# A change to a kernel

A Trainium2 kernel in Tile. Each change is traced through the code before it is run; then its result is given, and at the end why.

## The inputs

From the reference program:

~~~python
D_MODEL = 1024
BATCH = 1
SEQ = 512
DEPTH = 2
GRID_W = 64
CTX_LEN = 256
HEAD_DIM = 64
MIX_GROUP_WIDTH = D_MODEL // 2
ROPE_THETA = 10000.0
BLOCK_Q = 128
NORM_EPS = 1e-6
NEG_INF = -1e30
MLP_HIDDEN = 4 * D_MODEL
A_HEADS = MIX_GROUP_WIDTH // HEAD_DIM
A_KV_HEADS = A_HEADS // 4
B_HEADS = MIX_GROUP_WIDTH // HEAD_DIM
B_WIDTH = B_HEADS * HEAD_DIM
B_DECAY_LORA = 64
B_AAA_LORA = 64
B_GATE_LORA = 128
B_GN_EPS = 64e-5
B_IN = 3 * B_WIDTH + 2 * B_DECAY_LORA + 2 * B_AAA_LORA + B_GATE_LORA
C_HEADS = MIX_GROUP_WIDTH // HEAD_DIM
C_KV_HEADS = C_HEADS // 4
WINDOW = 128
D_HEAD_DIM = 64
D_HEADS = MIX_GROUP_WIDTH // D_HEAD_DIM
D_INNER = D_HEADS * D_HEAD_DIM
D_GROUPS = 2
D_STATE = 128
D_CONV = 5
D_XBC = D_INNER + 2 * D_GROUPS * D_STATE
CHUNK = 128
N_EVEN = (DEPTH + 1) // 2
N_ODD = DEPTH // 2
AB_SIZES = (A_HEADS * HEAD_DIM, A_KV_HEADS * HEAD_DIM, A_KV_HEADS * HEAD_DIM, B_IN)
AB_IN = sum(AB_SIZES)
CD_IN = sum(CD_SIZES)
F32 = jnp.float32
~~~

The reference program's inputs, by name, type and shape:

~~~text
x: float32 [1, 512, 1024]
c: float32 [1, 1024]
ctx: float32 [1, 256, 1024]
c_ctx: float32 [1024]
w_mod: float32 [2, 1024, 6144]
b_mod: float32 [2, 6144]
norm_mix: float32 [2, 1024]
norm_mlp: float32 [2, 1024]
w_out: float32 [2, 1024, 1024]
mlp_w1: float32 [2, 1024, 4096]
mlp_w2: float32 [2, 4096, 1024]
final_norm: float32 [1024]
ab_w_in: float32 [1, 1024, 2688]
a_q_norm: float32 [1, 64]
a_k_norm: float32 [1, 64]
b_mu_prev: float32 [1, 1920]
b_mu_next: float32 [1, 1920]
b_w0: float32 [1, 2, 512]
b_w2: float32 [1, 2, 64, 512]
b_a0: float32 [1, 2, 512]
b_a2: float32 [1, 2, 64, 512]
b_g2: float32 [1, 128, 512]
b_k_k: float32 [1, 512]
b_k_a: float32 [1, 512]
b_r_k: float32 [1, 8, 64]
b_ln_w: float32 [1, 512]
b_ln_b: float32 [1, 512]
cd_w_in: float32 [1, 1024, 2320]
c_sink: float32 [1, 8]
d_conv_w: float32 [1, 5, 1024]
d_conv_b: float32 [1, 1024]
d_dt_bias: float32 [1, 2, 8]
d_A_log: float32 [1, 2, 8]
d_D: float32 [1, 8]
d_norm_w: float32 [1, 512]
~~~

## The kernel

This version passes the check below. Parts that the changes do not touch are left out, as marked.

~~~python
import math
from contextlib import ExitStack
import numpy as np
import concourse.bass as bass
import concourse.tile as tile
from concourse import mybir
from concourse._compat import with_exitstack
F32 = mybir.dt.float32
F32R = mybir.dt.float32r
AF = mybir.ActivationFunctionType
ALU = mybir.AluOpType
AX = mybir.AxisListType
PSUM = bass.MemoryType.PSUM
DRAM = bass.MemoryType.DRAM
P = 128
D = 1024
KT = 8
NCTX = 256
NLAT = 512
NT = NCTX + NLAT
NTT = NT // P
# ... lines 22 to 25 left out
C = 32
NCH = NT // C
NB = NT // 64
WINDOW = 128
CTX_SEG = (0, NCTX, 1)
LAT_SEG = (NCTX, NLAT, 0)
HALVES = (slice(0, 64), slice(64, 128))
# ... lines 33 to 39 left out
class Cols:
    def __init__(self):
        self.at, self.parts, self.n = {}, [], 0
# ... lines 43 to 45 left out
        self.at[name] = (self.n, a.shape[1])
# ... lines 47 to 49 left out
        return np.ascontiguousarray(np.concatenate(self.parts, axis=1))
# ... lines 51 to 60 left out
    same = (p[:, None] // 64 == p[None, :] // 64).astype(f)
# ... lines 62 to 76 left out
    head, slot = p // 64, (p // 32) % 2
# ... lines 78 to 96 left out
def parameters(i):
# ... lines 98 to 103 left out
    c.add("kn", np.concatenate([i["a_k_norm"][0]] * 2))
    c.add("mup", feat(i["b_mu_prev"][0]))
    c.add("mun", feat(i["b_mu_next"][0]))
    c.add("w0", feat(i["b_w0"][0]))
    c.add("a0", feat(i["b_a0"][0]))
    c.add("kkw", feat(i["b_k_k"][0]))
    c.add("ka", feat(i["b_k_a"][0]))
    c.add("rk", feat(i["b_r_k"][0].reshape(-1)))
    c.add("lnw", feat(i["b_ln_w"][0]))
    c.add("lnb", feat(i["b_ln_b"][0]))
# ... lines 114 to 118 left out
    def rows(a):
        return np.broadcast_to(np.asarray(a).reshape(1, -1), (P, np.asarray(a).size))
    c.add("sink", rows(i["c_sink"][0]))
    c.add("dtb", rows(i["d_dt_bias"][0]))
    c.add("alog", rows(i["d_A_log"][0]))
    c.add("dskip", rows(i["d_D"][0]))
    return c
QPERM = np.concatenate([np.concatenate([np.arange(64) + 64 * h, np.arange(64) + 64 * (h + 4)]) for h in range(4)])
YPERM = np.arange(512).reshape(2, 2, 2, 64).transpose(0, 2, 1, 3).reshape(-1)
# ... lines 128 to 130 left out
def pack(i):
    i = {k: np.asarray(v) for k, v in i.items()}
# ... lines 133 to 137 left out
    o["lora"] = np.stack([i["b_w2"][0].reshape(P, 512), i["b_a2"][0].reshape(P, 512), i["b_g2"][0]])
# ... lines 139 to 146 left out
    o["win0"] = tiles_k(w[:, np.concatenate(cols)])
# ... lines 148 to 151 left out
    o["windt"] = np.ascontiguousarray(w[:, 2304:].reshape(KT, P, 16).transpose(1, 0, 2).reshape(P, KT * 16))
    rows = [np.concatenate([QPERM, 512 + n]) for n in (YPERM, np.arange(512))]
    o["wout"] = np.stack([tiles_k(i["w_out"][l][rows[l]]) for l in range(2)])
    o["w1"] = np.stack([tiles_k(i["mlp_w1"][l]) for l in range(2)])
# ... lines 156 to 162 stand in the diff
    V, A, G, T = nc.vector, nc.scalar, nc.gpsimd, nc.tensor
    def pool(name, bufs=1, space=bass.MemoryType.SB, stack=ctx, side="left"):
        waits = "pool" if space == DRAM else "tile"
        return stack.enter_context(tc.tile_pool(name=name, bufs=bufs, space=space, side=side, reuse_waits=waits))
    uid = [0]
    def u(s):
        uid[0] += 1
        return f"{s}_{uid[0]}"
# ... lines 171 to 177 left out
    def K(name, a=0, n=None):
        s, w = cc.at[name]
        return cst[:, s + a:s + (w if n is None else a + n)]
    def Q(name, a=0, n=None):
        s, w = pc.at[name]
        return par[:, s + a:s + (w if n is None else a + n)]
    ident, ones = K("ident"), K("ones")
    banks = {}
    def psum_pool(stack, side="left", **tags):
        for tag, v in tags.items():
            banks[tag] = v if isinstance(v, str) else (pool(u(f"ps_{tag}"), 1, PSUM, stack, side),) + v + (tag,)
    def psum(tag, name):
        if isinstance(banks[tag], str):
            tag = banks[tag]
        v = banks[tag]
        if isinstance(v, list):
            v.append(v.pop(0))
            v = v[0]
        p, bufs, n, tag = v
        return p.tile([P, 512 * n], F32, tag=tag, name=u(name), bufs=bufs)
    def split(hi, lo, src, lo_eng=None):
        A.activation(out=hi, in_=src, func=AF.Copy)
        (lo_eng or V).tensor_tensor(out=lo, in0=src, in1=hi.bitcast(F32), op=ALU.subtract)
    def weight(src, n=1024, pool=None):
        raw = wp.tile([P, 1024], F32, tag="wraw", name=u("wraw"), bufs=3)[:, 0:n]
        nc.sync.dma_start(raw, src)
        hi = (pool or wp).tile([P, 1024], F32R, tag="whi", name=u("whi"), bufs=3 if pool else 2)[:, 0:n]
# ... lines 205 to 212 stand in the diff
            for j, k in enumerate(ks):
                for ps, (wh, wl), w0 in items:
# ... lines 215 to 221 stand in the diff
        V.tensor_scalar(out=out, in0=tmp, scalar1=1.0, scalar2=0.5, op0=ALU.add, op1=ALU.mult)
    mhalf = cp.tile([P, 48], F32, name="mhalf")
    V.memset(mhalf, -0.5)
    def rsqrt(out, in_, scale, eps, n):
        V.tensor_scalar(out=out, in0=in_, scalar1=scale, scalar2=eps, op0=ALU.mult, op1=ALU.add)
        G.tensor_tensor(out=out, in0=out, in1=mhalf[:, 0:n], op=ALU.pow)
    modp = pool("mod")
    modT = modp.tile([P, 2, 48, 2], F32, name="modT")
    cs = modp.tile([P, KT, 32], F32, name="cs")
    V.memset(cs, 0.0)
    csg = modp.tile([P, KT * 2], F32, name="csg")
# ... lines 233 to 240 stand in the diff
                    wm = wp.tile([P, 1024], F32, tag="wraw", name=u("wmod"), bufs=3)
                    nc.sync.dma_start(wm, t["wmod"][3 * l + j - 1, k, n])
                for m in range(2):
                    r, c = 64 * n + 32 * m, slice(512 * m, 512 * m + 512)
                    if small is not None:
                        half = small.tile([P, 512], F32, tag="wm", name=u("wmod"), bufs=2)
                        nc.sync.dma_start(half, t["wmod"][3 * l + j - 1, k, n][:, c])
                    T.matmul(ps[r:r + 32, :], lhsT=cs[:, k, :], rhs=wm[:, c] if small is None else half,
                             start=k == 0, stop=k == KT - 1, tile_position=(0, r))
            yield
        if small is None:
            rows = wp.tile([P, 1024], F32, tag="wraw", name=u("mrows"), bufs=3)[:, 0:512]
# ... lines 253 to 259 stand in the diff
            out=modT[:, l, 16 * j:16 * j + 16, :].rearrange("p (n b) v -> p n b v", b=4),
            in0=pt.rearrange("p (b n r) -> p n b r", b=4, n=4)[:, :, :, 0:2],
            in1=Q("bmod", 48 * l + 16 * j, 16).rearrange("p (n b) -> p n b", b=4).unsqueeze(3).to_broadcast([P, 4, 4, 2]),
            op=ALU.add)
    def first_modulation(q, np_):
        ps = psum("mod", "mod")
        for kp in range(KT // 2):
            wm = np_.tile([P, 1024], F32, tag="wm", name=u("wmod"), bufs=6)
            nc.sync.dma_start(wm, t["wmod0"][q, kp])
            for j in range(2):
                k = 2 * kp + j
                for r in range(4):
                    T.matmul(ps[32 * r:32 * r + 32, 0:P], lhsT=cs[:, k, :], rhs=wm[:, 512 * j + P * r:512 * j + P * r + P],
                             start=k == 0, stop=k == KT - 1, tile_position=(0, 32 * r))
        rows = np_.tile([P, P], F32, tag="mrows", name=u("mrows"), bufs=2)
        V.tensor_copy(out=rows, in_=ps[:, 0:P])
        pt = psum("s", "modt")
        T.transpose(pt[:, 0:P], rows, ident)
        ks = slice(2 * q, 2 * q + 2)
        V.tensor_tensor(out=modT[:, 0, 0:16, :].rearrange("p (s k) v -> p s k v", s=2)[:, :, ks],
                        in0=pt[:, 0:P].rearrange("p (s k r) -> p s k r", s=2, k=2)[:, :, :, 0:2],
                        in1=Q("bmod", 0, 16).rearrange("p (s k) -> p s k", s=2)[:, :, ks].unsqueeze(3).to_broadcast([P, 2, 2, 2]),
                        op=ALU.add)
    def steps(*gens):
        for g in gens:
            for _ in g:
                yield
    def advance(gen):
        next(gen, None)
    def norm_scale(l, which, wname, a=None, k=0, n=KT):
        if a is None:
            a = modp.tile([P, KT, 2], F32, name=u("nscale"))
        V.scalar_tensor_tensor(out=a[:, k:k + n], in0=modT[:, l, 8 * which + k:8 * which + k + n, :], scalar=1.0,
                               in1=Q(wname, 8 * l + k, n).unsqueeze(2).to_broadcast([P, n, 2]),
                               op0=ALU.add, op1=ALU.mult)
        return a
    def mod(l, which, k, v):
        return modT[:, l, 8 * which + k, v:v + 1]
    onesr = cp.tile([P, P], F32R, name="onesr")
    V.tensor_copy(out=onesr, in_=ones)
    def add_squares(np_, acc, x, k, s, eng=G):
        ts = slice(s[0], s[0] + s[1])
        if k == 0:
            A.activation(out=acc[:, ts], in_=x[:, k, ts], func=AF.Square)
            return
        sq = np_.tile([P, NT], F32, tag="nsq", name=u("nsq"), bufs=2)
        A.activation(out=sq[:, ts], in_=x[:, k, ts], func=AF.Square)
        (V if k == KT - 1 else eng).tensor_tensor(out=acc[:, ts], in0=acc[:, ts], in1=sq[:, ts], op=ALU.add)
    def rms_rows(np_, acc, s, tag):
# ... lines 309 to 317 left out
        for j in (0, 1):
            V.tensor_tensor(out=dg[:, j, 0:n, :], in0=ident.unsqueeze(1).to_broadcast([P, n, P]),
                            in1=rr[j].bitcast(F32).unsqueeze(2).to_broadcast([P, n, P]), op=ALU.mult)
        bc = psum(tag, "nbc")[:, 0:n * P]
        for j in (0, 1):
            T.matmul(bc, lhsT=onesr, rhs=dg[:, j, 0:n, :], start=j == 0, stop=j == 1)
        return bc
    def norm_tile(np_, x, bc, a, l, shift, hh, hl, s, k, eng):
        ts = slice(s[0], s[0] + s[1])
        y = np_.tile([P, NT], F32, tag="ny", name=u("ny"), bufs=2)[:, ts]
        V.scalar_tensor_tensor(out=y, in0=x[:, k, ts], scalar=a[:, k, s[2]:s[2] + 1], in1=bc, op0=ALU.mult, op1=ALU.mult)
        A.activation(out=hh[:, k, ts], in_=y, func=AF.Identity, bias=mod(l, shift, k, s[2]))
        if eng is V:
            V.scalar_tensor_tensor(out=hl[:, k, ts], in0=y, scalar=mod(l, shift, k, s[2]),
                                   in1=hh[:, k, ts].bitcast(F32), op0=ALU.add, op1=ALU.subtract)
        else:
            G.tensor_scalar(out=y, in0=y, scalar1=mod(l, shift, k, s[2]), scalar2=None, op0=ALU.add)
            G.tensor_tensor(out=hl[:, k, ts], in0=y, in1=hh[:, k, ts].bitcast(F32), op=ALU.subtract)
    def norm_mod(np_, x, acc, a, l, shift, hh, hl, s, tag):
# ... lines 337 to 343 stand in the diff
    arD = [dr.tile([NTT, P, 4, 256], F32, name=f"arD{d}") for d in (0, 1)]
    kbD = [dr.tile([NTT, P, 4, 256], F32, name=f"kbD{d}") for d in (0, 1)]
    vD = dr.tile([NT, 2, 4, 64], F32, name="vD")
    g1D = dr.tile([4, P, NT], F32, name="g1D")
    g2D = dr.tile([4, P, NT], F32, name="g2D")
    oD = dr.tile([KT, P, NT], F32, name="oD")
    ttD = dr.tile([3, P, 1024], F32, name="ttD")
    rwp = pool("rwkv", stack=s0)
# ... lines 352 to 358 stand in the diff
        muc = rwp.tile([P, 15], F32, name="muc")
        V.tensor_tensor(out=muc, in0=Q("mup"), in1=Q("mun"), op=ALU.add)
        V.tensor_scalar(out=muc, in0=muc, scalar1=-1.0, scalar2=1.0, op0=ALU.mult, op1=ALU.add)
        with ExitStack() as sx:
            xp = pool("x0", stack=sx)
            x0 = xp.tile([P, KT, NT], F32, name="x0")
            with tc.high_priority():
                for k in range(KT):
                    (nc.sync if k % 2 else nc.scalar).dma_start(x0[:, k, :], t["x"][:, k * NT:(k + 1) * NT])
                acc = xp.tile([P, NT], F32, name="acc0")
                for k in range(KT):
                    for s in SEGS:
                        add_squares(xp, acc, x0, k, s, V)
                rb = xp.tile([P, NT], F32, name="rb")
                for s, tag in zip(SEGS, ("s", "l")):
                    A.activation(out=rb[:, s[0]:s[0] + s[1]], in_=rms_rows(xp, acc, s, tag), func=AF.Copy)
            a0 = modp.tile([P, KT, 2], F32, name="nscale")
            items = []
            for q in range(4):
                with tc.high_priority():
                    first_modulation(q, xp)
                    norm_scale(0, 1, "nmix", a0, 2 * q, 2)
                    for k in (2 * q, 2 * q + 1):
# ... lines 382 to 388 stand in the diff
                    nc.sync.dma_start(cst[:, 256:cc.n], t["const"][:, 256:cc.n])
            lead = [i[0] for i in items]
        ap = pool("a", stack=sa)
        aq = pool("a_last", stack=sa)
        lor = ap.tile([P, 3, 512], F32, name="lor")
        nc.scalar.dma_start(lor, t["lora"].rearrange("a p n -> p a n"))
        LORA = {"w2": lor[:, 0], "a2": lor[:, 1], "g2": lor[:, 2]}
        scan = ap.tile([P, 256], F32, name="scan")
        G.memset(scan, 1.0)
        G.memset(scan[:, ::C], 0.0)
        wah = ap.tile([P, 2, 8], F32, name="wah")
        for n, nm in enumerate(("w0", "a0")):
            V.tensor_scalar(out=wah[:, n], in0=Q(nm), scalar1=0.5, scalar2=None, op0=ALU.mult)
# ... lines 402 to 440 stand in the diff
        with tc.high_priority():
            wd = shifted(0, "wd", 1, lead[0], True)
        with tc.high_priority():
            ad = shifted(1, "ad", 1, lead[1])
            gd = shifted(2, "gd", 1, lead[2])
        A.activation(out=wd, in_=wd, func=AF.Tanh)
# ... lines 447 to 457 stand in the diff
        def load_k(p):
            k = shifted(3 + 3 * p, "fk", 2)
            sq = temp("sq")
            A.activation(out=sq, in_=k, func=AF.Square, scale=Q("kkw", p, 1))
            kps = psum("s", "kksum")
            token_sums(kps, 0, sq)
            kr = aq.tile([P, 12], F32, tag="kr", name=u("kr"), bufs=2)
# ... lines 465 to 490 stand in the diff
            V.tensor_tensor(out=a, in0=a, in1=kk, op=ALU.mult)
            kd.append(kd_)
            for n in range(0, NT, 256):
                V.tensor_tensor_scan(sg[:, n:n + 256], scan, sg[:, n:n + 256], 0.0, ALU.mult, ALU.add)
            e = ap.tile([P, NCH, C + 1], F32, tag="e", name=u("e"), bufs=2)
            ei = ap.tile([P, NCH, C + 1], F32, tag="ei", name=u("ei"), bufs=1)
            G.memset(e[:, :, 0:1], 1.0)
            G.memset(ei[:, :, 0:1], 1.0)
            A.activation(out=e[:, :, 1:C + 1], in_=ch(sg), func=AF.Exp, scale=-DECAY)
            A.activation(out=ei[:, :, 1:C + 1], in_=ch(sg), func=AF.Exp, scale=DECAY)
            A.activation(out=DD[d][:, p, :], in_=e[:, :, C], func=AF.Copy)
            ar = ap.tile([P, NCH, 2, C], F32, tag="ar", name=u("ar"), bufs=2)
            kb = ap.tile([P, NCH, 2, C], F32, tag="kb", name=u("kb"), bufs=2)
            inc, exc = slice(1, C + 1), slice(0, C)
# ... lines 505 to 509 left out
            V.tensor_tensor(out=ar[:, :, 1, :], in0=ch(kk), in1=fa_, op=ALU.mult)
            G.tensor_tensor(out=kb[:, :, d, :], in0=ch(kd_), in1=fb_, op=ALU.mult)
            V.tensor_tensor(out=kb[:, :, 1 - d, :], in0=ch(a), in1=fb_, op=ALU.mult)
            nc.sync.dma_start(arD[d][:, :, p, :].rearrange("i q c -> q i c"),
                                ar.rearrange("q (i c) s t -> q i (c s t)", i=NTT))
            nc.sync.dma_start(kbD[d][:, :, p, :].rearrange("i q c -> q i c"),
                                kb.rearrange("q (i c) s t -> q i (c s t)", i=NTT))
            mats.append((d, ar, kb))
        def tail(p, kd):
            r, v = rs_[p], vs[p]
            V.tensor_tensor(out=kd[0], in0=kd[0], in1=kd[1], op=ALU.add)
# ... lines 521 to 541 stand in the diff
            G.memset(n, 0.0)
            G.memset(n.rearrange("p a b -> p (a b)")[:, ::33], 1.0)
            tmp = aq.tile([P, 256], F32, tag="it", name=u("it"), bufs=1)
# ... lines 545 to 584 stand in the diff
            rsqrt(rr, sums[:, 0:12], 1.0 / 64, EPS, 12)
            lat = dst[:, NCTX:NT]
            pr = psum("l", "rot")[:, 0:512]
            T.matmul(pr, lhsT=K("perm"), rhs=lat, start=True, stop=True)
            rs = temp("rs")[:, 0:NLAT]
            V.tensor_tensor(out=rs, in0=pr, in1=K("sin"), op=ALU.mult)
            V.tensor_tensor(out=lat, in0=lat, in1=K("cos"), op=ALU.mult)
# ... lines 592 to 614 stand in the diff
        for p in range(4):
            kd, mats = [], []
            body(p, 0, kd, mats)
            if p < 3:
                load_k(p + 1)
            body(p, 1, kd, mats)
# ... lines 621 to 623 left out
            tail(p, kd)
            if p < 3:
                load_v(p + 1)
            for f in fillers[p]:
                f()
        for _ in mods:
            pass
    with ExitStack() as sb:
        psum_pool(sb, sc=(1, 2), pt=(2, 1), po=(1, 1), ch=(1, 1), zy=(2, 1))
        tp = pool("attention", stack=sb, side="right")
# ... lines 634 to 637 left out
        vtok = tp.tile([P, NTT, P], F32, name="vtok")
        nc.sync.dma_start(vtok, vaD)
        for g in (0, 1):
            kraw = wp.tile([P, 1024], F32R, tag="whi", name=u("kraw"), bufs=2)[:, 0:NT].bitcast(F32)
# ... lines 642 to 651 left out
        for n in range(3):
            G.memset(kbd[n], 0.0)
            V.tensor_tensor(out=ari[n].rearrange("p a c n -> p (a c) n")[:, :, 64:128], in0=ident[:, 0:64].unsqueeze(1).to_broadcast([P, 8, 64]),
                            in1=ident[:, 64:128].unsqueeze(1).to_broadcast([P, 8, 64]), op=ALU.add)
# ... lines 656 to 669 left out
        yacc = bp.tile([P, NTT, 2, 4, 64], F32, name="yacc")
        seen = set()
        turn = [0]
        def prepare(b):
# ... lines 674 to 693 left out
            def run():
                zks = {}
                for d in (0, 1):
# ... lines 697 to 703 left out
                    for m in (0, 1):
# ... lines 705 to 709 left out
                        pv = ps.rearrange("p (n x) -> p n x", x=P)
# ... lines 711 to 779 left out
        def outputs(state, win, j, vu):
            blk, ars, zs, _ = win
# ... lines 782 to 789 left out
            for d in (0, 1):
                i, c1, c = blk[d] // 2, blk[d] % 2, 1 - j if d else j
                dst = yacc[HALVES[c], i, c1].rearrange("p a e -> p (a e)")
                src = py[HALVES[d], 0:256]
# ... lines 794 to 806 left out
        def finish(tiles, ggs):
# ... lines 808 to 810 left out
            for j, i in enumerate(tiles):
# ... lines 812 to 815 left out
                sq = bp.tile([P, 8, 64], F32, tag="ysq", name=u("ysq"), bufs=1)
# ... lines 817 to 822 left out
            for j, i in enumerate(tiles):
# ... lines 824 to 826 left out
                pt = psum("zy", "yt")
# ... lines 828 to 839 left out
        def attend(qi, keys):
            kt0, kt1 = keys
            c0, c1 = 256 + P * kt0, 256 + P * kt1
            po = psum("po", "po")
            qr = wp.tile([P, 1024], F32R, tag="whi", name=u("qr"), bufs=2).bitcast(F32).rearrange("p (g j c) -> p g j c", g=2, j=4)
            for g in (0, 1):
                for o in HALVES:
                    nc.sync.dma_start(qr[o, g], qD[0:4, HALVES[g], P * qi:P * qi + P].rearrange("j q c -> q j c"))
            qs = wp.tile([P, 1024], F32R, tag="wlo", name=u("qs"), bufs=2).rearrange("p (g j c) -> p g j c", g=2, j=4)
            A.activation(out=qs, in_=qr, func=AF.Copy)
            V.tensor_tensor(out=qs[64:128], in0=qr[64:128], in1=qs[64:128].bitcast(F32), op=ALU.subtract)
            for g in (0, 1):
                r = HALVES[g]
                prob = []
                for j in range(4):
                    ps = psum("sc", "sc")
                    for s in SEGS:
                        if s[0] >= P * kt1:
                            continue
                        for m, kx in enumerate((kh, kl)):
                            T.matmul(ps[:, cols2(s)], lhsT=qs[:, g, j, :], rhs=kx[:, g, s[0]:s[0] + s[1]], start=m == 0, stop=m == 1)
                    st = tp.tile([P, 4], F32, tag="st", name=u("st"), bufs=6)
                    V.tensor_reduce(out=st[:, 0:1], in_=ps[:, c0:c1], op=ALU.max, axis=AX.X)
                    sc = sq8[:, qi, 2 * j + g:2 * j + g + 1]
                    V.tensor_scalar(out=st[:, 1:2], in0=st[:, 0:1], scalar1=sc, scalar2=-1.0, op0=ALU.mult, op1=ALU.mult)
                    pr = tp.tile([P, NT], F32, tag="prob", name=u("prob"), bufs=5)
                    pv = pr[:, 0:c1 - c0]
                    A.activation(out=pv, in_=ps[:, c0:c1], func=AF.Exp, scale=sc, bias=st[:, 1:2], accum_out=st[:, 2:3])
                    V.reciprocal(out=st[:, 3:4], in_=st[:, 2:3])
                    V.tensor_scalar(out=pv, in0=pv, scalar1=st[:, 3:4], scalar2=None, op0=ALU.mult)
                    prob.append(pr)
                    yield
                for kt in range(kt0, kt1):
                    pt = psum("pt", "pt")
                    for j in range(4):
                        T.transpose(pt[:, P * j:P * j + P], prob[j][:, P * (kt - kt0):P * (kt - kt0) + P], ident)
                    pts = tp.tile([P, 512], F32, tag="pts", name=u("pts"), bufs=2)
                    if kt % 2:
                        V.tensor_copy(out=pts, in_=pt)
                    else:
                        A.activation(out=pts, in_=pt, func=AF.Copy)
                    T.matmul(po[r, :], lhsT=vtok[:, kt, r], rhs=pts, start=kt == kt0, stop=kt == kt1 - 1, tile_position=(0, 64 * g))
                    yield
            o = tp.tile([P, 4, P], F32, tag="oa", name=u("oa"), bufs=1)
            A.activation(out=o.rearrange("p a c -> p (a c)"), in_=po, func=AF.Copy)
            nc.scalar.dma_start(oD[0:4, :, P * qi:P * qi + P].rearrange("a q c -> q a c"), o)
        def state_mixing(fill):
            state = None
            done = iter(())
            win, todo = prepare(0)
            for _ in todo:
                pass
            for b in range(NB):
                cur = win
# ... lines 894 to 896 left out
                if b < NB - 1:
                    win, todo = prepare(b + 1)
                for j in (0, 1):
                    with tc.high_priority():
                        vu, new = step(state, 2 * b + j, cur, j)
                    advance(fill)
                    outputs(state, cur, j, vu)
                    advance(fill)
                    state = new
                    for _ in range(3):
                        advance(todo)
                        advance(fill)
                    advance(done)
                if tiles:
# ... lines 911 to 917 stand in the diff
        for _ in attention:
            pass
    s0.close()
    xlp = pool("xlat", side="right")
    xl = xlp.tile([P, KT, NLAT], F32, name="xl")
    xc = xlp.tile([P, KT, NCTX], F32, name="xc")
# ... lines 924 to 927 left out
    class Stream:
        def __getitem__(self, ix):
            p, k, ts = ix
            if ts.start < NCTX:
                assert ts.stop <= NCTX
                return xc[p, k, ts]
            return xl[p, k, slice(ts.start - NCTX, ts.stop - NCTX)]
    x = Stream()
    class Latent:
        def __init__(self, t):
            self.t = t
        def __getitem__(self, ix):
            p, k, ts = ix
            return self.t[p, k, slice(ts.start - NCTX, ts.stop - NCTX)]
    def update(l, which, x, ps, m, segs):
        for s in segs:
            xs = x[:, m, s[0]:s[0] + s[1]]
            V.scalar_tensor_tensor(out=xs, in0=ps[:, cols2(s)], scalar=mod(l, which, m, s[2]), in1=xs, op0=ALU.mult, op1=ALU.add)
    def output_projection(l, x, half, pair, segs, then=None):
        for m in range(KT):
            w = weight(t["wout"][l, m][:, 512 * half:512 * half + 512], 512)
# ... lines 949 to 953 left out
    def load_o(mp, pair, half, segs):
        for s in segs:
            ts = slice(s[0], s[0] + s[1])
            for k in range(4):
                o = mp.tile([P, NT], F32, tag="relu", name=u("oload"), bufs=2)[:, 0:s[1]]
                nc.sync.dma_start(o, oD[4 * half + k][:, ts])
                split(pair[0][:, k, ts], pair[1][:, k, ts], o)
    def mlp(mp, md, l, x, segs, hh, hl, parts, square, then, side=iter(())):
        t0, t1 = segs[0][0], segs[-1][0] + segs[-1][1]
        ts = slice(t0, t1)
        for g in range(MLPG):
            dh, dl = dpair(md, g)
            for js in ((0, 1), (2,), (3,)) if g == 0 else ((0,), (1,), (2,), (3,)):
                items = []
                for j in js:
                    items.append((psum("w", "m1"), weight(t["w1"][l, 4 * g + j]), 0))
                    advance(side)
                product(items, hh, hl, range(KT), [(s,) for s in parts] if len(js) > 1 else (segs,))
                for j, it in zip(js, items):
                    r = mp.tile([P, NT], F32, tag="relu", name=u("relu"), bufs=2)
                    A.activation(out=r[:, ts], in_=it[0][:, 256 + t0:256 + t1], func=AF.Relu)
                    A.activation(out=r[:, ts], in_=r[:, ts], func=AF.Square)
                    split(dh[:, j, ts], dl[:, j, ts], r[:, ts])
            last = g == MLPG - 1
            for part in [(s,) for s in parts] if last else (segs,):
# ... lines 979 to 992 left out
    with ExitStack() as sc:
        psum_pool(sc, w=(3, 2), s=(1, 1), mod=(1, 1))
# ... lines 995 to 1002 left out
        scale = norm_scale(0, 4, "nmlp")
# ... lines 1004 to 1010 left out
        mods = steps(*(modulation(1, j) for j in range(3)))
# ... lines 1012 to 1025 left out
    with ExitStack() as sh:
        psum_pool(sh, w=(2, 2), l="pt", s="pt")
        sp = pool("l1", stack=sh)
        def temp(name):
            return sp.tile([P, NT], F32, tag="temp", name=u(name), bufs=3)
        def project(segs, *ns):
            items = [(psum("w", "win"), weight(t["win1"][n]), 0) for n in ns]
# ... lines 1033 to 1035 left out
        V.tensor_scalar(out=cw[:, 0:40], in0=Q("convw"), scalar1=0.5, scalar2=None, op0=ALU.mult)
        V.tensor_scalar(out=cw[:, 40:48], in0=Q("convb"), scalar1=0.5, scalar2=None, op0=ALU.mult)
        def conv(n, segs, dst):
# ... lines 1039 to 1049 left out
            sg = temp("sig")
            A.activation(out=sg[:, t0:t1], in_=f[:, t0:t1], func=AF.Tanh)
            V.scalar_tensor_tensor(out=dst, in0=sg[:, t0:t1], scalar=1.0, in1=f[:, t0:t1], op0=ALU.add, op1=ALU.mult)
        def to_tokens(src, dst, tag="l"):
# ... lines 1054 to 1063 left out
        def rotary1(dst, ps):
            raw = temp("rraw")
# ... lines 1066 to 1072 left out
        pk, pv = project(SEGS, 8, 9)
        kf1 = temp("kf1")
        A.activation(out=kf1[:, 0:NCTX], in_=pk[:, 256:512], func=AF.Copy)
# ... lines 1076 to 1082 left out
        A.activation(out=vr, in_=pv[:, 256:1024], func=AF.Copy)
# ... lines 1084 to 1096 left out
        ps = psum("w", "dt")
# ... lines 1098 to 1103 left out
        V.tensor_copy(out=dr_[0:16], in_=ps[0:16, 256:1024])
        pt = psum("s", "dtT")
# ... lines 1106 to 1108 left out
        def small(name):
# ... lines 1110 to 1113 left out
        V.tensor_tensor(out=dt, in0=pt[:, 0:96].rearrange("p (i c) -> p i c", c=16), in1=rows6("dtb"), op=ALU.add)
        A.activation(out=w1, in_=dt, func=AF.Abs)
        A.activation(out=w1, in_=w1, func=AF.Exp, scale=-1.0)
        V.tensor_scalar(out=w2_, in0=w1, scalar1=2.0, scalar2=None, op0=ALU.add)
        V.reciprocal(out=w2_, in_=w2_)
        V.tensor_tensor(out=w1, in0=w1, in1=w2_, op=ALU.mult)
        V.tensor_tensor(out=w2_, in0=w1, in1=w1, op=ALU.mult)
        V.tensor_scalar(out=w3, in0=w2_, scalar1=2.0 / 17, scalar2=None, op0=ALU.mult)
        for n in (15, 13, 11, 9, 7, 5, 3):
            V.scalar_tensor_tensor(out=w3, in0=w3, scalar=2.0 / n, in1=w2_, op0=ALU.add, op1=ALU.mult)
        V.scalar_tensor_tensor(out=w3, in0=w3, scalar=2.0, in1=w1, op0=ALU.add, op1=ALU.mult)
        V.scalar_tensor_tensor(out=dt, in0=dt, scalar=0.0, in1=w3, op0=ALU.max, op1=ALU.add)
        am = sp.tile([P, 16], F32, name="am")
        A.activation(out=am, in_=Q("alog"), func=AF.Exp)
        V.tensor_scalar(out=am, in0=am, scalar1=-1.0, scalar2=None, op0=ALU.mult)
        V.tensor_tensor(out=dta, in0=dt, in1=am.unsqueeze(1).to_broadcast(N6), op=ALU.mult)
        pt = psum("s", "acs")
# ... lines 1131 to 1137 left out
        V.tensor_scalar(out=nacs, in0=acs, scalar1=-1.0, scalar2=None, op0=ALU.mult)
        A.activation(out=eacs, in_=acs, func=AF.Exp)
        A.activation(out=cdec, in_=sums[:, 2], func=AF.Exp)
        V.tensor_tensor(out=wst, in0=sums[:, 2], in1=acs, op=ALU.subtract)
        A.activation(out=wst, in_=wst, func=AF.Exp)
        V.tensor_tensor(out=wst, in0=wst, in1=dt, op=ALU.mult)
        def attend1(qi):
# ... lines 1145 to 1147 left out
            po = psum("po", "po")
            for g in (0, 1):
                r = slice(64 * g, 64 * g + 64)
                prob = []
                for j in range(4):
# ... lines 1153 to 1168 left out
                    pv = pr[:, 0:256 + P * n]
# ... lines 1170 to 1176 left out
                for m, kt in enumerate(kts):
                    pt = psum("pt", "pt")
# ... lines 1179 to 1188 left out
            pv = po.rearrange("p (a c) -> p a c", c=P)
            A.activation(out=oh, in_=pv, func=AF.Copy)
            V.tensor_tensor(out=ol, in0=pv, in1=oh.bitcast(F32), op=ALU.subtract)
        attention = steps(*(attend1(qi) for qi in range(2, NTT)))
# ... lines 1193 to 1196 left out
        def project_z(half):
            ps = psum("w", "z")
            for n in (0, 1):
                wh, wl = weight(t["winz"][half, n])
                for i in range(4):
                    ts = slice(NCTX + P * i, NCTX + P * i + P)
# ... lines 1203 to 1228 left out
    with ExitStack() as si:
        hps.close()
        psum_pool(si, yd=(1, 1), ss=(2, 1), pt2=(1, 1))
# ... lines 1232 to 1259 left out
        def own(i):
            ts = slice(P * (i - 2), P * (i - 2) + P)
# ... lines 1262 to 1295 left out
        def rest(i):
            ts = slice(P * (i - 2), P * (i - 2) + P)
            y = ys[i]
            for d in (0, 1):
                po = psum("ss", "yo")
# ... lines 1301 to 1308 left out
            for g in (0, 1):
                sq = sp.tile([P, 256], F32, tag="gsq", name=u("gsq"), bufs=1)
# ... lines 1311 to 1315 left out
            pt = psum("ss", "yT")
# ... lines 1317 to 1329 left out
        todo, before = states(), iter(())
# ... lines 1331 to 1338 left out
        for _ in before:
            go(1)
        for _ in attention:
            pass
    with ExitStack() as so:
        psum_pool(so, w2=(1, 2))
# ... lines 1345 to 1347 left out
    with ExitStack() as se:
        psum_pool(se, s=(1, 1), mod=(1, 1), w=(3, 2))
# ... lines 1350 to 1355 left out
        scale = norm_scale(1, 4, "nmlp")
# ... lines 1357 to 1360 left out
        def to_out(s):
            ts = slice(s[0] - NCTX, s[0] - NCTX + s[1])
            bc = rms_rows(mp, acc, s, "s" if s[0] == NCTX else "mod")
# ... lines 1364 to 1384 left out
~~~

## The check

Each version is built for the chip and then run in the instruction-level simulator with its race detector on. The run must end, and the outputs must be finite and agree with the reference within bounds. A version can fail by a data race, a semaphore race, a deadlock, NaN or inf, wrong values, a read of memory that it has not written, or a refusal by the build. The simulator fills memory that was never written with NaN and refuses most reads of bytes that still belong to an earlier tile. Tile gives a tile its slot at its first write; tiles of one tag take their slots in the order in which the code first writes them, while other ready work may be reordered; a deadlock over slots is found when the kernel is built.

## Change 1, to the kernel above

~~~diff
--- before.py
+++ after.py
@@ -156,7 +156,11 @@
     w2 = i["mlp_w2"].reshape(2, MLPG, 4, P, 4, 2, P)
     o["w2"] = np.ascontiguousarray(w2.transpose(0, 1, 4, 3, 5, 2, 6).reshape(2, MLPG, 4, P, 1024))
     return o
-MODS = [0]*3+[1]*20
+INVS = 'GVV'
+FILL = '[[],[q_[3]],[q_[2]],[aqk,avv,q_[0],q_[1]]]'
+AMODS = [1,2]
+BMODS = []
+MODS = [1]*30
 @with_exitstack
 def tile_trunk(ctx: ExitStack, tc: tile.TileContext, t: dict, out, cc: Cols, pc: Cols):
     nc = tc.nc
@@ -205,8 +209,18 @@
         lo = (pool or wp).tile([P, 1024], F32R, tag="wlo", name=u("wlo"), bufs=3 if pool else 2)[:, 0:n]
         split(hi, lo, raw)
         return hi, lo
+    SEGS = (CTX_SEG, LAT_SEG)
     def cols2(seg):
         return slice(256 + seg[0], 256 + seg[0] + seg[1])
+    class Split:
+        def __init__(self, tags, name):
+            self.parts = {s[0]: psum(tag, name)[:, 0:s[1]] for tag, s in zip(tags, SEGS)}
+        def __call__(self, s):
+            return self.parts[s[0]]
+    def part(ps, s):
+        return ps(s) if isinstance(ps, Split) else ps[:, cols2(s)]
+    def tokens(s):
+        return slice(s[0], s[0] + s[1])
     def product(items, xh, xl, ks, segs, first=True, last=True, k0=0):
         n = len(ks)
         for sg in segs:
@@ -215,7 +229,7 @@
                     c = slice(w0 + 128 * (k0 + j), w0 + 128 * (k0 + j + 1))
                     for q, (a, b) in enumerate(((wh, xh), (wh, xl), (wl, xh))):
                         for s in sg:
-                            T.matmul(ps[:, cols2(s)], lhsT=a[:, c], rhs=b[:, k, s[0]:s[0] + s[1]],
+                            T.matmul(part(ps, s), lhsT=a[:, c], rhs=b[:, k, s[0]:s[0] + s[1]],
                                      start=first and j == 0 and q == 0, stop=last and j == n - 1 and q == 2)
     def sigmoid(out, in_, tmp, halfbias=None):
         A.activation(out=tmp, in_=in_, func=AF.Tanh, scale=0.5, **({} if halfbias is None else {"bias": halfbias}))
@@ -233,8 +247,8 @@
     sigmoid(csg, Q("cv"), csg)
     V.tensor_tensor(out=cs[:, :, 0:2], in0=Q("cv").rearrange("p (k v) -> p k v", v=2),
                     in1=csg.rearrange("p (k v) -> p k v", v=2), op=ALU.mult)
-    def modulation(l, j, small=None):
-        ps = psum("mod", "mod")
+    def modulation(l, j, small=None, tags=("mod", "s")):
+        ps = psum(tags[0], "mod")
         for k in range(KT):
             for n in range(2):
                 if small is None:
@@ -253,7 +267,7 @@
         else:
             rows = small.tile([P, 512], F32, tag="wm", name=u("mrows"), bufs=2)
         V.tensor_copy(out=rows, in_=ps)
-        pt = psum("s", "modt")
+        pt = psum(tags[1], "modt")
         for b in range(4):
             T.transpose(pt[:, 128 * b:128 * b + 128], rows[:, 128 * b:128 * b + 128], ident)
         V.tensor_tensor(
@@ -337,7 +351,6 @@
         bc = rms_rows(np_, acc, s, tag)
         for k in range(KT):
             norm_tile(np_, x, bc, a, l, shift, hh, hl, s, k, G if s[2] else V)
-    SEGS = (CTX_SEG, LAT_SEG)
     s0 = ctx.enter_context(ExitStack())
     qD = dr.tile([5, P, NT], F32, name="qD")
     vaD = dr.tile([P, NTT, P], F32, name="vaD")
@@ -352,7 +365,7 @@
     DD = [rwp.tile([P, 4, NCH], F32, name=f"DD{d}") for d in (0, 1)]
     sq8 = rwp.tile([P, NTT, 8], F32, name="sq8")
     with ExitStack() as sa:
-        psum_pool(sa, w=(2, 2), l=(1, 2), s=(1, 1), mod=(1, 1))
+        psum_pool(sa, w=(3, 1), l=(3, 1), s=(1, 1), mod=(1, 1))
         hp_ = pool("h", stack=sa, side="right")
         hh = hp_.tile([P, KT, NT], F32R, name="hh")
         hl = hp_.tile([P, KT, NT], F32R, name="hl")
@@ -382,7 +395,7 @@
                         for s in SEGS:
                             norm_tile(xp, x0, rb[:, s[0]:s[0] + s[1]], a0, 0, 0, hh, hl, s, k, V)
                 if q == 0:
-                    items = [(psum("l" if n == 2 else "w", "win"), weight(t["win0"][n], pool=xp), 0) for n in range(3)]
+                    items = [(Split(("ww", "wl", "ll")[n], "win"), weight(t["win0"][n], pool=xp), 0) for n in range(3)]
                 for it in [items] if q < 3 else [[i] for i in items]:
                     product(it, hh, hl, range(2 * q, 2 * q + 2), [(s,) for s in SEGS], q == 0, q == 3, 2 * q)
                 if q == 2:
@@ -402,39 +415,40 @@
         kac = ap.tile([P, 4], F32, name="kac")
         V.tensor_scalar(out=kac, in0=Q("ka"), scalar1=-1.0, scalar2=1.0, op0=ALU.mult, op1=ALU.add)
         def project(*ns):
-            items = [(psum("w", "win"), weight(t["win0"][n]), 0) for n in ns]
+            items = [(Split("ww", "win"), weight(t["win0"][n]), 0) for n in ns]
             product(items, hh, hl, range(KT), (SEGS,) if len(ns) == 1 else [(s,) for s in SEGS])
             for _ in ns:
-                for _ in range(MODS[n]):
+                for _ in range(MODS[ns[0]]):
                     advance(mods)
             return items[0][0] if len(ns) == 1 else [i[0] for i in items]
-        mods = steps(modulation(0, 1), modulation(0, 2))
+        mods = steps(*(modulation(0, j) for j in AMODS))
         def shifted(n, name, bufs=2, ps=None, copy=False):
             if ps is None:
                 ps = project(n)
-            src = ps[:, 256:1024]
-            if copy:
-                src = temp("raw")
-                A.activation(out=src, in_=ps[:, 256:1024], func=AF.Copy)
             i = F_INDEX[F_ORDER[n]]
             f = ap.tile([P, NT], F32, tag=name, name=u(name), bufs=bufs)
-            A.activation(out=f, in_=src, func=AF.Identity, scale=muc[:, i:i + 1])
             for s in SEGS:
-                a, b = s[0], s[0] + s[1]
-                V.scalar_tensor_tensor(out=f[:, a + 1:b], in0=src[:, a:b - 1], scalar=Q("mup", i, 1), in1=f[:, a + 1:b],
-                                       op0=ALU.mult, op1=ALU.add)
-                V.scalar_tensor_tensor(out=f[:, a:b - 1], in0=src[:, a + 1:b], scalar=Q("mun", i, 1), in1=f[:, a:b - 1],
-                                       op0=ALU.mult, op1=ALU.add)
+                ts, src = tokens(s), ps(s)
+                if copy:
+                    src = temp("raw")[:, ts]
+                    A.activation(out=src, in_=ps(s), func=AF.Copy)
+                y = f[:, ts]
+                A.activation(out=y, in_=src, func=AF.Identity, scale=muc[:, i:i + 1])
+                for o, r, m in ((slice(1, s[1]), slice(0, s[1] - 1), "mup"), (slice(0, s[1] - 1), slice(1, s[1]), "mun")):
+                    V.scalar_tensor_tensor(out=y[:, o], in0=src[:, r], scalar=Q(m, i, 1), in1=y[:, o], op0=ALU.mult, op1=ALU.add)
             return f
+        def tile_of(ps, i):
+            s = SEGS[i >= NCTX // P]
+            return ps(s)[:, P * i - s[0]:P * i - s[0] + P]
         def token_sums(ps, c, sq):
             for i in range(NTT):
                 T.matmul(ps[:, c + 2 * i:c + 2 * i + 2], lhsT=sq[:, P * i:P * i + P], rhs=K("blk2"), start=True, stop=True)
         def token_broadcast(r, name):
             e = temp("tbc").rearrange("p (i h e) -> p i h e", i=NTT, h=2)
             V.tensor_copy(out=e, in_=r.rearrange("p (i h) -> p i h", h=2).unsqueeze(3).to_broadcast([P, NTT, 2, 64]))
-            ps = psum("l", name)
+            ps = Split("ll", name)
             for i in range(NTT):
-                T.matmul(ps[:, 256 + P * i:256 + P * i + P], lhsT=e[:, i, :, :].rearrange("p h e -> p (h e)"), rhs=ident, start=True, stop=True)
+                T.matmul(tile_of(ps, i), lhsT=e[:, i, :, :].rearrange("p h e -> p (h e)"), rhs=ident, start=True, stop=True)
             return ps
         def temp(name):
             return aq.tile([P, NT], F32, tag="temp", name=u(name), bufs=3)
@@ -447,11 +461,11 @@
         sigmoid(gd, gd, gd)
         abm = [None] * 3
         def lora(wname, d, p, src):
-            ps = psum("w" if p == 3 and wname == "w2" else "l", "lora")
+            ps = Split("ll", "lora")
             r = slice(64 * d, 64 * d + 64)
             for s in SEGS:
-                T.matmul(ps[:, cols2(s)], lhsT=LORA[wname][r, P * p:P * p + P], rhs=src[r, s[0]:s[0] + s[1]], start=True, stop=True)
-            return ps[:, 256:1024]
+                T.matmul(ps(s), lhsT=LORA[wname][r, P * p:P * p + P], rhs=src[r, s[0]:s[0] + s[1]], start=True, stop=True)
+            return ps
         def ch(x):
             return x.rearrange("p (c t) -> p c t", t=C)
         ks, kks, rs_, vs = {}, {}, {}, {}
@@ -465,26 +479,34 @@
             rsqrt(kr, kps[:, 0:12], 1.0, 1e-12, 12)
             kk = ap.tile([P, NT], F32, tag="kk", name=u("kk"), bufs=2)
             bc = token_broadcast(kr, "kkbc")
-            V.scalar_tensor_tensor(out=kk, in0=k, scalar=Q("kkw", p, 1), in1=bc[:, 256:1024], op0=ALU.mult, op1=ALU.mult)
+            for s in SEGS:
+                ts = tokens(s)
+                V.scalar_tensor_tensor(out=kk[:, ts], in0=k[:, ts], scalar=Q("kkw", p, 1), in1=bc(s), op0=ALU.mult, op1=ALU.mult)
             ks[p], kks[p] = k, kk
         def load_r(p):
             rs_[p] = shifted(4 + 3 * p, "fr", 2)
         def load_v(p):
             v = vs[p] = shifted(5 + 3 * p, "fv", 2)
             vt = temp("vt").rearrange("p (i c) -> p i c", c=P)
-            pv = psum("l", "vt")
+            pv = Split("ll", "vt")
             for i in range(NTT):
-                T.transpose(pv[:, 256 + P * i:256 + P * i + P], v[:, P * i:P * i + P], ident)
-            A.activation(out=vt.rearrange("p i c -> p (i c)"), in_=pv[:, 256:1024], func=AF.Copy)
+                T.transpose(tile_of(pv, i), v[:, P * i:P * i + P], ident)
+            for s in SEGS:
+                A.activation(out=vt.rearrange("p i c -> p (i c)")[:, tokens(s)], in_=pv(s), func=AF.Copy)
             for h in (0, 1):
                 nc.sync.dma_start(vD[:, h, p, :].rearrange("(i q) e -> q i e", q=P), vt[:, :, 64 * h:64 * h + 64])
         def body(p, d, kd, mats):
             k, kk, r = ks[p], kks[p], rs_[p]
             sg = ap.tile([P, NT], F32, tag="sg", name=u("sg"), bufs=2)
-            A.activation(out=sg, in_=lora("w2", d, p, wd), func=AF.Tanh, scale=0.5, bias=wah[:, 0, 4 * d + p:4 * d + p + 1])
+            ps = lora("w2", d, p, wd)
+            for s in SEGS:
+                A.activation(out=sg[:, tokens(s)], in_=ps(s), func=AF.Tanh, scale=0.5, bias=wah[:, 0, 4 * d + p:4 * d + p + 1])
             A.activation(out=sg, in_=sg, func=AF.Copy, scale=0.5, bias=0.5)
             a = ap.tile([P, NT], F32, tag="aa", name=u("aa"), bufs=2)
-            sigmoid(a, lora("a2", d, p, ad), a, wah[:, 1, 4 * d + p:4 * d + p + 1])
+            ps = lora("a2", d, p, ad)
+            for s in SEGS:
+                A.activation(out=a[:, tokens(s)], in_=ps(s), func=AF.Tanh, scale=0.5, bias=wah[:, 1, 4 * d + p:4 * d + p + 1])
+            V.tensor_scalar(out=a, in0=a, scalar1=1.0, scalar2=0.5, op0=ALU.add, op1=ALU.mult)
             kd_ = ap.tile([P, NT], F32, tag="kd", name=u("kd"), bufs=2)
             G.tensor_scalar(out=kd_, in0=a, scalar1=Q("ka", p, 1), scalar2=kac[:, p:p + 1], op0=ALU.mult, op1=ALU.add)
             G.tensor_tensor(out=kd_, in0=kd_, in1=k, op=ALU.mult)
@@ -521,21 +543,24 @@
             V.tensor_tensor(out=kd[0], in0=kd[0], in1=r, op=ALU.mult)
             rkb = ap.tile([P, P], F32, tag="rkb", name=u("rkb"), bufs=1)
             V.tensor_scalar(out=rkb, in0=K("blk"), scalar1=Q("rk", p, 1), scalar2=None, op0=ALU.mult)
-            pb = psum("l", "bonus")
+            pb = Split("ll", "bonus")
             for s in SEGS:
-                T.matmul(pb[:, cols2(s)], lhsT=rkb, rhs=kd[0][:, s[0]:s[0] + s[1]], start=True, stop=True)
-            g2 = temp("g2")
-            V.tensor_tensor(out=g2, in0=v, in1=pb[:, 256:1024], op=ALU.mult)
-            pg = psum("l", "gate")
+                T.matmul(pb(s), lhsT=rkb, rhs=kd[0][:, tokens(s)], start=True, stop=True)
+            g1, g2 = temp("g1"), temp("g2")
             for s in SEGS:
-                T.matmul(pg[:, cols2(s)], lhsT=LORA["g2"][:, P * p:P * p + P], rhs=gd[:, s[0]:s[0] + s[1]], start=True, stop=True)
-            V.scalar_tensor_tensor(out=g2, in0=g2, scalar=Q("lnb", p, 1), in1=pg[:, 256:1024], op0=ALU.add, op1=ALU.mult)
-            g1 = temp("g1")
-            A.activation(out=g1, in_=pg[:, 256:1024], func=AF.Copy, scale=Q("lnw", p, 1))
+                V.tensor_tensor(out=g2[:, tokens(s)], in0=v[:, tokens(s)], in1=pb(s), op=ALU.mult)
+            pg = Split("ll", "gate")
+            for s in SEGS:
+                T.matmul(pg(s), lhsT=LORA["g2"][:, P * p:P * p + P], rhs=gd[:, tokens(s)], start=True, stop=True)
+            for s in SEGS:
+                y = g2[:, tokens(s)]
+                V.scalar_tensor_tensor(out=y, in0=y, scalar=Q("lnb", p, 1), in1=pg(s), op0=ALU.add, op1=ALU.mult)
+                A.activation(out=g1[:, tokens(s)], in_=pg(s), func=AF.Copy, scale=Q("lnw", p, 1))
             for dst, g in ((g1D, g1), (g2D, g2)):
                 for h in (0, 1):
                     nc.sync.dma_start(dst[2 * (p // 2) + h, HALVES[p % 2]], g[HALVES[h]])
-        def inverse(g):
+        INV = [eval(q) for q in INVS]
+        def inverse(g, eng):
             m = aq.tile([P, 32, 32], F32, tag="im", name=u("im"), bufs=1)
             V.transpose(m.rearrange("p a b -> p (a b)"), abm[g])
             n = abm[g]
@@ -545,40 +570,44 @@
             for s in range(31):
                 rows, w = 31 - s, s + 1
                 tm = tmp[:, 0:rows * w].rearrange("p (a b) -> p a b", b=w)
-                V.tensor_tensor(out=tm, in0=m[:, s + 1:32, s:s + 1].to_broadcast([P, rows, w]),
+                eng.tensor_tensor(out=tm, in0=m[:, s + 1:32, s:s + 1].to_broadcast([P, rows, w]),
                                 in1=n[:, s:s + 1, 0:w].to_broadcast([P, rows, w]), op=ALU.mult)
-                V.tensor_tensor(out=n[:, s + 1:32, 0:w], in0=n[:, s + 1:32, 0:w], in1=tm, op=ALU.subtract)
+                eng.tensor_tensor(out=n[:, s + 1:32, 0:w], in0=n[:, s + 1:32, 0:w], in1=tm, op=ALU.subtract)
             V.transpose(m[0:64].rearrange("p a b -> p (a b)"), n[0:64].rearrange("p a b -> p (a b)"))
             V.transpose(m[64:128].rearrange("p a b -> p (a b)"), n[64:128].rearrange("p a b -> p b a"))
             nc.sync.dma_start(ttD[g], m.rearrange("p a b -> p (a b)"))
         def triangles(p, mats):
-            ps = psum("l", "ab")
-            psv = ps[:, 256:1024].rearrange("q (c y) -> q c y", y=C)
+            ps = Split("ll", "ab")
+            psv = [ps(s).rearrange("q (c y) -> q c y", y=C) for s in SEGS]
+            n0 = NCTX // C
             for d, ar, kb in mats:
                 for c in range(NCH):
                     for h in (0, 1):
                         rows = slice(64 * h, 64 * h + 64)
                         q = 2 * d + h
                         l, r = (kb[rows, c, 1, :], ar[rows, c, 1, :]) if d == 0 else (ar[rows, c, 1, :], kb[rows, c, 0, :])
-                        T.matmul(psv[32 * q:32 * q + 32, c, :], lhsT=l, rhs=r, start=True, stop=True, tile_position=(64 * h, 32 * q))
+                        T.matmul(psv[c >= n0][32 * q:32 * q + 32, c - (n0 if c >= n0 else 0), :], lhsT=l, rhs=r,
+                                 start=True, stop=True, tile_position=(64 * h, 32 * q))
             c0 = 0
             while c0 < NCH:
                 g, at = divmod(NCH * p + c0, 32)
-                n = min(32 - at, NCH - c0)
+                n = min(32 - at, (n0 if c0 < n0 else NCH) - c0)
                 if at == 0:
                     abm[g] = aq.tile([P, 32, 32], F32, tag="abm", name=u("abm"), bufs=2)
-                V.tensor_tensor(out=abm[g][:, :, at:at + n], in0=psv[:, c0:c0 + n, :].rearrange("q c y -> q y c"),
+                b = c0 - (n0 if c0 >= n0 else 0)
+                V.tensor_tensor(out=abm[g][:, :, at:at + n], in0=psv[c0 >= n0][:, b:b + n, :].rearrange("q c y -> q y c"),
                                 in1=K("abmask").unsqueeze(2).to_broadcast([P, 32, n]), op=ALU.mult)
                 c0 += n
             for g in range(NCH * p // 32, NCH * (p + 1) // 32):
                 with tc.high_priority(-400 if g < 2 else None):
-                    inverse(g)
+                    inverse(g, INV[g])
         def attention_qk(n, nm, j):
             ps = project(n)
             dst = aq.tile([P, NT], F32, tag="qf", name=u("qf"), bufs=1)
-            A.activation(out=dst, in_=ps[:, 256:1024], func=AF.Copy, scale=Q(nm))
             sq = temp("sq")
-            A.activation(out=sq, in_=ps[:, 256:1024], func=AF.Square)
+            for s in SEGS:
+                A.activation(out=dst[:, tokens(s)], in_=ps(s), func=AF.Copy, scale=Q(nm))
+                A.activation(out=sq[:, tokens(s)], in_=ps(s), func=AF.Square)
             sums = psum("s", "qksum")
             token_sums(sums, 0, sq)
             rr = aq.tile([P, 12], F32, tag="kr", name=u("rr"), bufs=2)
@@ -592,23 +621,28 @@
             V.tensor_tensor(out=lat, in0=lat, in1=rs, op=ALU.add)
             if j is None:
                 bc = token_broadcast(rr, "kbc")
-                V.tensor_tensor(out=dst, in0=dst, in1=bc[:, 256:1024], op=ALU.mult)
+                for s in SEGS:
+                    V.tensor_tensor(out=dst[:, tokens(s)], in0=dst[:, tokens(s)], in1=bc(s), op=ALU.mult)
             else:
                 V.tensor_scalar(out=sq8[:, :, 2 * j:2 * j + 2], in0=rr.rearrange("p (i h) -> p i h", h=2), scalar1=0.125, scalar2=None, op0=ALU.mult)
             nc.scalar.dma_start(qD[4 if j is None else j], dst)
         def attention_v():
             ps = project(16)
             vraw = temp("vraw")
-            A.activation(out=vraw, in_=ps[:, 256:1024], func=AF.Copy)
-            pv = psum("l", "vtok")
+            for s in SEGS:
+                A.activation(out=vraw[:, tokens(s)], in_=ps(s), func=AF.Copy)
+            pv = Split("ll", "vtok")
             for i in range(NTT):
-                T.transpose(pv[:, 256 + P * i:256 + P * i + P], vraw[:, P * i:P * i + P], ident)
+                T.transpose(tile_of(pv, i), vraw[:, P * i:P * i + P], ident)
             vt = temp("vtok")
-            A.activation(out=vt, in_=pv[:, 256:1024], func=AF.Copy)
+            for s in SEGS:
+                A.activation(out=vt[:, tokens(s)], in_=pv(s), func=AF.Copy)
             nc.scalar.dma_start(vaD.rearrange("p i c -> p (i c)"), vt)
         def attention_q(j):
             return lambda: attention_qk(17 + j, "qn", j)
-        fillers = [[], [attention_q(3)], [attention_q(2)], [lambda: attention_qk(15, "kn", None), attention_v, attention_q(0), attention_q(1)]]
+        aqk, avv = lambda: attention_qk(15, "kn", None), attention_v
+        q_ = [attention_q(j) for j in range(4)]
+        fillers = eval(FILL)
         load_k(0)
         load_r(0)
         load_v(0)
@@ -911,7 +945,10 @@
                     done = steps(done, finish(tiles, ggs))
             for _ in done:
                 pass
-        attention = steps(*(attend(qi, (0, 2) if qi < 2 else (0, NTT)) for qi in range(NTT)))
+        fill = [attend(qi, (0, 2) if qi < 2 else (0, NTT)) for qi in range(NTT)]
+        for at, j in BMODS:
+            fill.insert(at, modulation(0, j, tags=("po", "pt")))
+        attention = steps(*fill)
         for _ in range(40):
             advance(attention)
         state_mixing(attention)
~~~

### Trace

1. The hunks, in order.
- Constants: `INVS='GVV'`, `FILL`, `AMODS=[1,2]`, `BMODS=[]`; `MODS` becomes `[1]*30`.
- `SEGS` moves up; new `Split` (one PSUM tile per segment), `part`, `tokens`.
- `product` writes `part(ps, s)`.
- `modulation` gains `tags`, default `("mod","s")`.
- Old `SEGS` line removed.
- Pool of `sa`: `w=(3,1)`, `l=(3,1)`.
- Lead items use `Split` with "ww", "wl", "ll".
- `project`, `shifted`, `tile_of`, `token_broadcast` work per segment.
- `lora` returns a `Split("ll")`.
- `load_k`, `load_v`, `body` evacuate per segment.
- `tail`: `g1`, `g2` created together; `inverse` gains `eng`.
- `inverse` loop on `eng`; `triangles` splits `psv`; `attention_qk` per segment.
- `attention_v` per segment; `fillers = eval(FILL)`.
- `fill` list, with nothing inserted.

2. PSUM space and shapes. Banks are 3+3+1+1 = 8, before 4+2+1+1 = 8. Each tile is `[P, 512]` fp32, one bank. The views are `[:, 0:256]` and `[:, 0:512]`, both inside it. The rotary `psum("l","rot")[:, 0:512]` and `rms_rows(..., "l")` with `n * P` at most 512 still fit.

3. Do the lead items fit their slots? Item 0 takes w, w; item 1 takes w (context) and l (latent); item 2 takes l, l. That is three w and three l, all open from q=0 to q=3. The earlier `l` tile that `rms_rows` returns is released by `A.activation(out=rb[...])`, which needs none of them. `first_modulation` uses only "mod" and "s". Release comes in the three `shifted(..., lead[n])` calls, which take no new PSUM tile because `ps` is given.

4. Accumulation flags. `start=first and j == 0 and q == 0` fires once per item and segment. The Trainium skill, "PSUM — Partial Sum Buffer", states that a start matmul clears the written-bits of its whole bank on the quadrants written. Each segment owns its bank, so no group's bits are cleared by another.

5. Can `Split("ww")` deadlock with three slots? Every `project` call passes one index. Projection k takes two slots and k+1's context tile takes the third. Its latent tile waits for a release by the readers of projection k, in `shifted`, `attention_qk` or `attention_v`, written earlier and independent of k+1. For `l`, each `Split("ll")` has its readers written before the next `Split("ll")` is made: `lora` by the Tanh pair, `pb` by the `g2` products, `bc` by the `kk` lines. In `attention_qk`, `pr` is consumed into `rs` before `kbc`. At most two `l` tiles are needed at once.

6. Tag "temp", `bufs=3`. `shifted` with `copy` makes two temps, each read within its own segment at `[:, ts]`, the columns just written. In `tail` first writes go `g2` then `g1`, as before. In `attention_qk` the sequence is `sq`, `rs`, `tbc`, with `sq` finished after `token_sums`. No fourth live temp arises.

7. `shifted` indices. For the latent segment `y = f[:, 256:768]` and `src` has 512 columns. `y[:, 1:512] += mup*src[:, 0:511]` and `y[:, 0:511] += mun*src[:, 1:512]` equal the old `a+1:b`, `a:b-1` pairs. One PSUM tensor input at most per Vector instruction: `y` is SBUF.

8. `tile_of`: i=0,1 give `SEGS[False]`, columns 0 and 128; i=2 gives `SEGS[True]`, column 0; i=5 gives 640-256 = 384 to 512. All columns read by `pv(s)` and `bc(s)` are written.

9. Modulation pacing. Each `modulation` yields once per k, 8 times. Projections 3 to 20 advance 18 times: 8, then the ninth finishes the first and begins the second; the seventeenth finishes the second. `MODS[n]` for n of 3 or more was 1 already, and `ns[0]` is the only index. The default tags give the old tiles.

10. `triangles` evacuation, `n0 = 8`, `NCH = 24`. p=0: c0=0, at 0, n 8, `psv[0][0:8]`; c0=8, at 8, n 16, b 0. p=1: c0=0, g 0, at 24, n 8; c0=8, g 1, at 0, n 16. p=2: c0=0, g 1, at 16, n 8; c0=8, at 24, n 8, b 0; c0=16, g 2, at 0, n 8, b 8. p=3: g 2, at 8, n 8; at 16, n 16. Every `abm[g]` gets 32 columns, and `psv[1]` has 16 chunks.

11. Do the triangle matmuls of two row tiles collide? Row tile is `64*h`, output quadrant is `q = 2*d+h`. Writes with different h land in different quadrants, and one quadrant always receives the same row tile. The PSUM page records the collision for row tiles in one bank and one quadrant, and warns more broadly by bank. The old tile put chunks 0 to 7 in one bank and 8 to 23 in the next, so the bank sharing is identical and the change adds no pairing.

12. Same-bank readers. In `tail`, Vector and Scalar both read `pg(s)`; both read `ps(s)` in `shifted`. Tile serializes same-bank pairs of two engines within a tile, and each bank is now a whole tile.

13. `inverse(0, G)`: are the operands legal on GpSimd? `m`, `tmp` and `n` come from `aq`, SBUF, fp32; ops are `mult` and `subtract`. The line that reshapes `n` is left out, unchanged. At s=0, `tm` is 31×1; at s=15, 16×16 = 256, filling `tmp` exactly; at s=30, 1×31. The new feature is a zero-step broadcast in both inputs on GpSimd; whether the builder accepts it there the Trainium skill does not say. Neighbours are `G.memset(n, ...)` before and the alternating pair after. The Trainium skill, "GPSIMD Engine Reference", warns that consecutive Pool instructions are no barrier across cores. Here each instruction reads the partitions its own core wrote, and Tile tracks the read-after-write on `tm` and `n`. `V.transpose` into `m` and out of `n` are cross-engine dependences on the same tiles, which Tile guards with semaphores. The shared SBUF port only delays.

14. Slots around the slower inverse: `im` and `it` have `bufs=1`, so `inverse(1)` waits for `dma_start(ttD[0], m)`; `abm[2]` waits for the release of `abm[0]` at the final transposes of `inverse(0)`. Both were written earlier. Whether lines 621 to 623 defer `triangles` is not shown.

15. The `eval` calls. `eval(FILL)` stands in the function body, where `q_`, `aqk`, `avv` are locals, and yields the old list. `[eval(q) for q in INVS]` needs `G` and `V` visible inside a comprehension. From Python 3.12 comprehensions are inlined and see the function's locals. On older versions the comprehension has its own scope, and `G` is not a module global, so a `NameError` would stop the build. The interpreter version is not given.

16. Later callers: `part` falls back to `ps[:, cols2(s)]` for plain tiles in `mlp` and layer 1; `BMODS` is empty, so `attention` is unchanged.

17. Weighing. No index, slot or accumulation fault follows from the printed lines. Two risks remain, both at build: name lookup in the `INVS` comprehension, then broadcast operands on GpSimd. Neither is established. The riskiest new access is the six simultaneous lead accumulators, closed by `w=(3, 1), l=(3, 1)` against `("ww", "wl", "ll")`. The forecast is a pass.

Verdict before the run: it passes the check (chance of passing: 66 in 100).

### Result

The version passed the check.

## Why change 1 passed

A near version deadlocked:

~~~text
DeadlockException: Deadlock detected!
Tile win_48_285 (needed by I-321, InstMatmult from kernel.py::232) is waiting for a slot of tag 'w' of pool 'ps_w_1' (bufs=3); all of that tag's slots are held by win_42_276, win_43_277, win_47_284.
Tile whi_117_834 (needed by I-836, InstActivation from kernel.py::203) is waiting for a slot of tag 'whi' of pool 'weights' (bufs=2); all of that tag's slots are held by whi_111_771, whi_98_683.
Tile wmod_169_1236 (needed by I-1237, InstDMACopy from kernel.py::256) is waiting for a slot of tag 'wraw' of pool 'weights' (bufs=3); all of that tag's slots are held by wraw_116_832, wraw_136_946, wraw_166_1182.
[cut]
~~~

From that version to this one (the hunks that bear on the fault; 9 others are left out):

~~~diff
--- before.py
+++ after.py
@@ -214,6 +214,6 @@
         return slice(256 + seg[0], 256 + seg[0] + seg[1])
     class Split:
-        def __init__(self, tag, name):
-            self.parts = {s[0]: psum(tag, name)[:, 0:s[1]] for s in SEGS}
+        def __init__(self, tags, name):
+            self.parts = {s[0]: psum(tag, name)[:, 0:s[1]] for tag, s in zip(tags, SEGS)}
         def __call__(self, s):
             return self.parts[s[0]]
@@ -396,5 +396,5 @@
                             norm_tile(xp, x0, rb[:, s[0]:s[0] + s[1]], a0, 0, 0, hh, hl, s, k, V)
                 if q == 0:
-                    items = [(Split("l" if n == 2 else "w", "win"), weight(t["win0"][n], pool=xp), 0) for n in range(3)]
+                    items = [(Split(("ww", "wl", "ll")[n], "win"), weight(t["win0"][n], pool=xp), 0) for n in range(3)]
                 for it in [items] if q < 3 else [[i] for i in items]:
                     product(it, hh, hl, range(2 * q, 2 * q + 2), [(s,) for s in SEGS], q == 0, q == 3, 2 * q)
~~~

The tightest place is the three lead projections. Each `Split` takes two one-bank PSUM tiles, and all six accumulate from `q == 0` to `q == 3`. `Split(("ww", "wl", "ll")[n], "win")` asks for three tiles of tag `w` and three of tag `l`, which is exactly what `w=(3, 1), l=(3, 1)` provides.

In the near version `Split` gave both segments one tag, and `"l" if n == 2 else "w"` put items 0 and 1 on `w`: four tiles for three slots. The message shows this count: `win_48_285` waits for tag 'w' with `bufs=3`, held by `win_42_276`, `win_43_277` and `win_47_284`. The holders are released only by the `shifted(..., lead[n])` reads, written after the loop. The message is cut before the cycle closes. Likely those reads need tiles of `ap` and `aq`, which open after `xp` closes, while `xp` holds weights that the blocked matmul still has to read. The `whi` and `wraw` waits likely follow from the first.

The rule comes from the code and the message: tiles of one tag that are live together must not outnumber its `bufs`. The earlier kernel was protected by one two-bank tile per item: two in `w=(2, 2)`, one in `l=(1, 2)`. The pass settles nothing about the chip.

The trace in hindsight. Step 3 decided it: three `w` and three `l` against three slots each.

Step 13 is false in "The line that reshapes `n` is left out": `n = abm[g]`, already `[P, 32, 32]`, is printed and `G.memset(n, 0.0)` follows directly. Step 5's "At most two `l` tiles are needed at once" fails for the lead items, which hold three. Step 9's "`MODS[n]` for n of 3 or more was 1 already" misreads the old line: in the old `project`, `n` is bound only inside the comprehension, so `MODS[n]` takes the `n` of the enclosing function, which the printed lines leave at 1 after `for n, nm in enumerate(("w0", "a0"))`. `MODS[1]` was 0, so the old projections did not advance `mods`, and `for _ in mods` ran both modulations at the end; the pacing is new with `MODS[ns[0]]`.

The run settles steps 13 and 15: the broadcast operands on GpSimd built, and `eval(q)` found `G`. Step 2's bound on `n * P` rested on left-out lines of `rms_rows`; step 14 left the call of `triangles` open. Step 11 rested on unchanged bank sharing; two row tiles writing one bank on a chip is not run.

To carry over. When a multi-bank PSUM tile is split into one tile per segment, recount per tag how many accumulators stay open together until their last reader, and compare that count with the tag's `bufs`.
